# Row-statistic matmuls and the final-norm tail of the last token group, reordered and shared out over the engines

A Trainium2 kernel in Tile, reviewed for correctness before it was run.

## The reference

~~~python
import jax, jax.numpy as jnp
from jax import lax
import numpy as np
D_MODEL = 1024
BATCH = 1
SEQ = 2048
DEPTH = 1
DEC_BATCH = 1
DEC_SEQ = 32
PAST_LEN = 1024
CHUNK = 64
MIX_WIDTH = D_MODEL
SGU_WIDTH = MIX_WIDTH // 2
SGU_GROUPS = 4
SGU_GROUP_DIM = SGU_WIDTH // SGU_GROUPS
SGU_CHUNK = 128
DN_WIDTH = MIX_WIDTH - SGU_WIDTH
DN_HEADS = 4
DN_HEAD_DIM = DN_WIDTH // DN_HEADS
CONV_W = 4
CONV_CH = 3 * DN_WIDTH
D_FF = 4 * D_MODEL
IN_WIDTH = 2 * SGU_WIDTH + CONV_CH + DN_WIDTH + 2 * DN_HEADS
EPS = 1e-6
kernel_name = "hybrid_sgu_gdn_stream_step"
def rmsnorm(x, g):
    xf = x.astype(jnp.float32)
    y = xf * lax.rsqrt(jnp.mean(xf * xf, axis=-1, keepdims=True) + EPS)
    return (y * g.astype(jnp.float32)).astype(x.dtype)
def l2norm(x):
    xf = x.astype(jnp.float32)
    return xf * lax.rsqrt(jnp.sum(xf * xf, axis=-1, keepdims=True) + EPS)
def spatial_gating(u, v, w_s, b_s):
    B, L, _ = u.shape
    P = SGU_CHUNK if L % SGU_CHUNK == 0 else L
    n = L // P
    blk = jnp.arange(P) // CHUNK
    mask = blk[None, :] <= blk[:, None]
    w = jnp.where(mask[None], w_s[:, :P, :P], 0).astype(v.dtype)
    vb = v.reshape(B, n, P, SGU_GROUPS, SGU_GROUP_DIM)
    bias = jnp.swapaxes(b_s[:, :P], 0, 1)[None, None, :, :, None]
    s = jnp.einsum('gpq,bnqgc->bnpgc', w, vb) + bias.astype(v.dtype)
    return u * s.reshape(B, L, SGU_WIDTH)
def causal_conv(x, buf, w):
    L = x.shape[1]
    xp = jnp.concatenate([buf.astype(x.dtype), x], axis=1)
    y = xp[:, 0:L] * w[0]
    for i in range(1, CONV_W):
        y = y + xp[:, i:i + L] * w[i]
    return y, xp[:, -(CONV_W - 1):]
def gated_delta_rule(q, k, v, beta, g, s0):
    B, L, H, Dk = q.shape
    Dv = v.shape[-1]
    C = CHUNK if L % CHUNK == 0 else L
    n = L // C
    def blk(t):
        t = t.reshape((B, n, C, H) + t.shape[3:])
        return jnp.moveaxis(t, 3, 1)
    q, k, v, beta, g = blk(q), blk(k), blk(v), blk(beta), blk(g)
    gc = jnp.cumsum(g, axis=-1)
    diff = gc[..., :, None] - gc[..., None, :]
    idx = jnp.arange(C)
    incl = idx[:, None] >= idx[None, :]
    strict = idx[:, None] > idx[None, :]
    dec_incl = jnp.exp(jnp.where(incl, diff, -jnp.inf))
    dec_strict = jnp.where(strict, dec_incl, 0.0)
    kb = k * beta[..., None]
    a = jnp.einsum('bhnid,bhnjd->bhnij', kb, k) * dec_strict
    lmat = a + jnp.eye(C, dtype=a.dtype)
    rhs = jnp.concatenate([v * beta[..., None], kb * jnp.exp(gc)[..., None]], axis=-1)
    sol = lax.linalg.triangular_solve(lmat, rhs, left_side=True, lower=True, unit_diagonal=True)
    u_c, w_c = sol[..., :Dv], sol[..., Dv:]
    attn = jnp.einsum('bhnid,bhnjd->bhnij', q, k) * dec_incl
    qg = q * jnp.exp(gc)[..., None]
    kg = k * jnp.exp(gc[..., -1:] - gc)[..., None]
    glast = jnp.exp(gc[..., -1])
    xs = (jnp.moveaxis(u_c, 2, 0), jnp.moveaxis(w_c, 2, 0), jnp.moveaxis(attn, 2, 0),
          jnp.moveaxis(qg, 2, 0), jnp.moveaxis(kg, 2, 0), jnp.moveaxis(glast, 2, 0))
    def step(s, inp):
        u_i, w_i, attn_i, qg_i, kg_i, gl_i = inp
        v_new = u_i - jnp.einsum('bhck,bhkv->bhcv', w_i, s)
        o = jnp.einsum('bhck,bhkv->bhcv', qg_i, s) + jnp.einsum('bhij,bhjv->bhiv', attn_i, v_new)
        s = s * gl_i[..., None, None] + jnp.einsum('bhck,bhcv->bhkv', kg_i, v_new)
        return s, o
    s_fin, o = lax.scan(step, s0, xs)
    o = jnp.transpose(o, (1, 0, 3, 2, 4)).reshape(B, L, H, Dv)
    return o, s_fin
def mixer(h, conv_buf, s0, w_in, sgu_norm_g, sgu_w, sgu_b, conv_w, dt_bias, a_log, dn_norm_g, w_out):
    B, L, _ = h.shape
    p = h @ w_in
    o1 = 2 * SGU_WIDTH
    o2 = o1 + CONV_CH
    o3 = o2 + DN_WIDTH
    uv, qkv, z, ab = p[..., :o1], p[..., o1:o2], p[..., o2:o3], p[..., o3:]
    uv = jax.nn.gelu(uv)
    u, v = uv[..., :SGU_WIDTH], uv[..., SGU_WIDTH:]
    v = rmsnorm(v, sgu_norm_g)
    a_out = spatial_gating(u, v, sgu_w, sgu_b)
    qkv, new_buf = causal_conv(qkv, conv_buf, conv_w)
    qkv = jax.nn.silu(qkv).reshape(B, L, 3 * DN_HEADS, DN_HEAD_DIM)
    q = l2norm(qkv[:, :, :DN_HEADS]) * (DN_HEAD_DIM ** -0.5)
    k = l2norm(qkv[:, :, DN_HEADS:2 * DN_HEADS])
    vv = qkv[:, :, 2 * DN_HEADS:].astype(jnp.float32)
    abf = ab.astype(jnp.float32)
    beta = jax.nn.sigmoid(abf[..., :DN_HEADS])
    g = -jnp.exp(a_log.astype(jnp.float32)) * jax.nn.softplus(abf[..., DN_HEADS:] + dt_bias.astype(jnp.float32))
    o, s_new = gated_delta_rule(q, k, vv, beta, g, s0.astype(jnp.float32))
    zf = jax.nn.silu(z.astype(jnp.float32)).reshape(B, L, DN_HEADS, DN_HEAD_DIM)
    b_out = (rmsnorm(o, dn_norm_g) * zf).astype(h.dtype).reshape(B, L, DN_WIDTH)
    out = jnp.concatenate([a_out, b_out], axis=-1) @ w_out
    return out, new_buf, s_new, v
def trunk(x, c, conv_state, delta_state, ada_w, ada_b, norm_mix_g, norm_ffn_g, w_in, sgu_norm_g,
          sgu_w, sgu_b, conv_w, dt_bias, a_log, dn_norm_g, w_out, w_up, w_down, final_norm_g):
    convs, deltas, vrows = [], [], []
    cs = jax.nn.silu(c)
    for l in range(DEPTH):
        mod = (cs @ ada_w[l] + ada_b[l])[:, None, :]
        sh1, sc1, gt1, sh2, sc2, gt2 = jnp.split(mod, 6, axis=-1)
        h = rmsnorm(x, norm_mix_g[l]) * (1 + sc1) + sh1
        m, nb, ns, vr = mixer(h, conv_state[l], delta_state[l], w_in[l], sgu_norm_g[l], sgu_w[l], sgu_b[l],
                              conv_w[l], dt_bias[l], a_log[l], dn_norm_g[l], w_out[l])
        x = x + gt1 * m
        h = rmsnorm(x, norm_ffn_g[l]) * (1 + sc2) + sh2
        x = x + gt2 * (jnp.square(jax.nn.relu(h @ w_up[l])) @ w_down[l])
        convs.append(nb)
        deltas.append(ns.astype(x.dtype))
        vrows.append(vr)
    y = rmsnorm(x, final_norm_g)
    return y, jnp.stack(convs), jnp.stack(deltas), jnp.stack(vrows)
def setup_inputs(seed: int = 0) -> dict:
    key = jax.random.key(seed)
    ks = jax.random.split(key, 24)
    f32 = jnp.float32
    nrm = lambda k, s, sc: jax.random.normal(k, s, f32) * sc
    dt = jnp.exp(jax.random.uniform(ks[15], (DEPTH, DN_HEADS), f32, np.log(1e-3), np.log(1e-1)))
    return {
        "x_prompt": nrm(ks[0], (BATCH, SEQ, D_MODEL), 1.0),
        "x_sample": nrm(ks[1], (DEC_BATCH, DEC_SEQ, D_MODEL), 1.0),
        "c_prompt": nrm(ks[2], (BATCH, D_MODEL), 1.0),
        "c_sample": nrm(ks[3], (DEC_BATCH, D_MODEL), 1.0),
        "state_conv": nrm(ks[4], (DEPTH, DEC_BATCH, CONV_W - 1, CONV_CH), 1.0),
        "state_delta": nrm(ks[5], (DEPTH, DEC_BATCH, DN_HEADS, DN_HEAD_DIM, DN_HEAD_DIM), 0.1),
        "ada_w": nrm(ks[6], (DEPTH, D_MODEL, 6 * D_MODEL), D_MODEL ** -0.5),
        "ada_b": nrm(ks[7], (DEPTH, 6 * D_MODEL), 0.02),
        "norm_mix_g": 1.0 + nrm(ks[8], (DEPTH, D_MODEL), 0.02),
        "norm_ffn_g": 1.0 + nrm(ks[9], (DEPTH, D_MODEL), 0.02),
        "w_in": nrm(ks[10], (DEPTH, D_MODEL, IN_WIDTH), D_MODEL ** -0.5),
        "sgu_norm_g": 1.0 + nrm(ks[11], (DEPTH, SGU_WIDTH), 0.02),
        "sgu_w": nrm(ks[12], (DEPTH, SGU_GROUPS, SGU_CHUNK, SGU_CHUNK), SGU_CHUNK ** -0.5),
        "sgu_b": nrm(ks[13], (DEPTH, SGU_GROUPS, SGU_CHUNK), 0.02),
        "conv_w": nrm(ks[14], (DEPTH, CONV_W, CONV_CH), CONV_W ** -0.5),
        "dt_bias": dt + jnp.log(-jnp.expm1(-dt)),
        "a_log": jnp.log(jax.random.uniform(ks[16], (DEPTH, DN_HEADS), f32, 1.0, 16.0)),
        "dn_norm_g": 1.0 + nrm(ks[17], (DEPTH, DN_HEAD_DIM), 0.02),
        "w_out": nrm(ks[18], (DEPTH, MIX_WIDTH, D_MODEL), MIX_WIDTH ** -0.5),
        "w_up": nrm(ks[19], (DEPTH, D_MODEL, D_FF), D_MODEL ** -0.5),
        "w_down": nrm(ks[20], (DEPTH, D_FF, D_MODEL), D_FF ** -0.5),
        "final_norm_g": 1.0 + nrm(ks[21], (D_MODEL,), 0.02),
    }
def reference(x_prompt, x_sample, c_prompt, c_sample, state_conv, state_delta, ada_w, ada_b, norm_mix_g,
              norm_ffn_g, w_in, sgu_norm_g, sgu_w, sgu_b, conv_w, dt_bias, a_log, dn_norm_g, w_out, w_up,
              w_down, final_norm_g):
    conv0 = jnp.zeros((DEPTH, x_prompt.shape[0], CONV_W - 1, CONV_CH), x_prompt.dtype)
    delta0 = jnp.zeros((DEPTH, x_prompt.shape[0], DN_HEADS, DN_HEAD_DIM, DN_HEAD_DIM), jnp.float32)
    y_prompt, prompt_conv, prompt_delta, _ = trunk(
        x_prompt, c_prompt, conv0, delta0, ada_w, ada_b, norm_mix_g, norm_ffn_g, w_in, sgu_norm_g,
        sgu_w, sgu_b, conv_w, dt_bias, a_log, dn_norm_g, w_out, w_up, w_down, final_norm_g)
    y_sample, sample_conv, sample_delta, sample_sgu_v = trunk(
        x_sample, c_sample, state_conv, state_delta, ada_w, ada_b, norm_mix_g, norm_ffn_g, w_in, sgu_norm_g,
        sgu_w, sgu_b, conv_w, dt_bias, a_log, dn_norm_g, w_out, w_up, w_down, final_norm_g)
    return (y_prompt, y_sample, prompt_conv, prompt_delta, sample_conv, sample_delta, sample_sgu_v)
_drawn_inputs = setup_inputs
def setup_inputs(seed=0):
    import zlib
    import numpy as np
    out = dict(_drawn_inputs(seed))
    spreads = {}
    factors = {'norm_ffn_g': 3.59, 'sgu_b': 7.951, 'dn_norm_g': 8.0, 'final_norm_g': 2.803}
    for name, (base, spread) in spreads.items():
        noise = np.random.default_rng([zlib.crc32(name.encode()), seed]).standard_normal(out[name].shape)
        drawn = base * np.exp(spread * noise) if base else spread * noise
        out[name] = __import__('jax').numpy.asarray(drawn.astype(out[name].dtype))
    for name, factor in factors.items():
        out[name] = (out[name] * factor).astype(out[name].dtype)
    return out
~~~

## The kernel before

This version passed the check below.

Parts that the change does not touch are left out, as marked.

~~~python
import heapq
import numpy as np
import concourse.bass as bass
import concourse.tile as tile
from concourse import mybir
F32 = mybir.dt.float32
F32R = mybir.dt.float32r
AF = mybir.ActivationFunctionType
ALU = mybir.AluOpType
ET = mybir.EngineType
PSUM = bass.MemoryType.PSUM
DRAM = bass.MemoryType.DRAM
P = 128
D = 1024
KT = 8
NP_ = 2048
NS = 32
T = NP_ + NS
H = 4
EPS = 1e-6
NEG = -1.0e30
GROUPS = [[(0, 512), (512, 512)], [(0, 400), (400, 400), (800, 256)]]
T0 = [0, 1024]
TW = [1024, 1056]
CHUNKS = [list(range(0, 8)), list(range(8, 17))]
WZ = 260
GB = [348, 348, 344]
FT = [0, 696, 1392]
G = 348
NB = 3
SETTLE = 6
SLABW = 8 * WZ
NC_ = 17
SLOT = 1056
HALF = 528
NSLOT = 28
PE, DVE, ACT, POOL, DMA, NONE = range(6)
TABLES = {AF.Silu: "silu", AF.Gelu_apprx_tanh: "gelu", AF.Exp: "exp", AF.Ln: "ln"}
DMA_LATENCY = 3500
LATENCY = {(PE, DVE): 230, (PE, ACT): 230, (PE, POOL): 230, (DVE, PE): 380, (DVE, DVE): 130, (DVE, ACT): 160,
           (DVE, POOL): 190, (DVE, DMA): 150, (ACT, PE): 370, (ACT, DVE): 175, (ACT, ACT): 180, (ACT, POOL): 210,
           (ACT, DMA): 150, (POOL, PE): 390, (POOL, DVE): 100, (POOL, ACT): 130, (POOL, POOL): 130, (POOL, DMA): 100}
PORT = 100
CHAIN, INV, LOCAL, EVAC, GEMM, IDLE = range(6)
ORDER = [list(range(10)), [0, 2, 3, 4, 5, 6, 7, 1, 8, 9]]
# ... lines 46 to 148 left out
class Program:
    def __init__(self):
        self.ops = []
        self.prio = EVAC
    def at(self, prio):
        prog = self
        class At:
# ... lines 156 to 178 left out
    def schedule(self):
# ... lines 180 to 190 left out
        def release(i, t):
# ... lines 192 to 194 left out
            else:
                heapq.heappush(wait[o.eng], (t, i))
        def finish(i, start, end):
            o = ops[i]
            o.start = start
# ... lines 200 to 214 left out
        while True:
            best = None
            for e in range(5):
# ... lines 218 to 223 left out
                if wait[e]:
                    at, i = wait[e][0]
                    at = max(free[e], at, shared if ops[i].port else 0.0)
                    t = at if t is None else min(t, at)
# ... lines 228 to 231 left out
            t, e = best
            while wait[e] and wait[e][0][0] <= t:
                i = heapq.heappop(wait[e])[1]
                heapq.heappush(ready[e][ops[i].port], key[i])
# ... lines 236 to 257 left out
class Kern:
    def __init__(self, tc, i, o):
        self.tc, self.nc, self.i, self.o = tc, tc.nc, i, o
        self.p = Program()
    def act(self, out, in_, func, scale=None, bias=None, accum=None):
        nc = self.nc
        c = (52 if in_.whole else 94) + 0.833 * out.n
# ... lines 265 to 273 left out
    def tt(self, out, a, b, op, eng=DVE):
# ... lines 275 to 282 left out
        self.p.op(eng, c, lambda: e.tensor_tensor(out=R(out), in0=R(a), in1=R(b), op=op), [out], [a, b])
    def stt(self, out, a, s, b, op0, op1):
        nc = self.nc
        c = 68 + 1.042 * out.n + (62 if isinstance(s, View) else 0)
# ... lines 287 to 309 left out
    def dma(self, out, in_, n=None):
# ... lines 311 to 314 left out
        self.p.op(DMA, max(500, x), lambda: nc.sync.dma_start(out=R(out), in_=R(in_)), [out], [in_], lat=DMA_LATENCY + min(0, x - 500))
    def mms(self, calls, cost):
        nc = self.nc
        def fn():
# ... lines 319 to 331 left out
    def sbuf(self, name, shape, dtype=F32):
        t = self.per.tile(list(shape), dtype, name=name)
        return Mem(int(np.prod(shape[1:]))).view(0, shape, lambda: t)
    def dram(self, name, shape, dtype=F32):
        t = self.dr.tile(list(shape), dtype, name=name)
        return Mem(int(np.prod(shape[1:])), shape[0]).view(0, shape, lambda: t)
    def slot(self, s, lo, shape):
# ... lines 339 to 341 left out
        def real():
            x = box["t"][: shape[0], lo : lo + n]
            if len(shape) == 3:
                x = x.rearrange("p (a b) -> p a b", a=shape[1])
            if len(shape) == 4:
                x = x.rearrange("p (a b c) -> p a b c", a=shape[1], b=shape[2])
            return x
        return box["m"].view(lo, shape, real)
    def era(self, s, dtype):
        box = self.slots[s]
        def fn():
            box["t"] = self.slp.tile([P, SLOT], dtype, tag=f"s{s}", name=f"s{s}")
        self.p.op(NONE, 0.0, fn, [box["m"].view(0, (P, SLOT), None)], [])
    def bank(self, tag):
        ring = self.banks[tag]
        b = ring.pop(0)
        ring.append(b)
        cell = {}
        def fn():
            cell["t"] = self.psp.tile([P, 512], F32, tag=f"b{b}", name=f"{tag}{b}")
# ... lines 362 to 367 left out
    def new(self, tag, shape=None):
        r = self.rings[tag]
        s, lo = r.pop(0)
        r.append((s, lo))
        return self.slot(s, lo, shape or self.rshape[tag])
    def half(self, tag, w=512):
        return self.new(tag, (P, w))
    def slab(self, src, n):
# ... lines 376 to 378 left out
        def fn():
            cell["h"] = self.slabs.tile([P, SLABW], F32R, tag=f"wh{k}", name="wh")
            cell["l"] = self.slabs.tile([P, SLABW], F32R, tag=f"wl{k}", name="wl")
# ... lines 382 to 385 left out
        for e in range(2):
            s = slice(e * n // 2, (e + 1) * n // 2)
            raw = raws[0][:, : n // 2]
            raws.append(raws.pop(0))
            self.dma(raw, src[:, s])
            self.act(wh[:, s], raw, AF.Copy)
            self.tt(wl[:, s], raw, wh[:, s].f32(), ALU.subtract)
        return wh, wl
# ... lines 394 to 407 left out
    def run(self):
        tc, nc = self.tc, self.nc
        engines = {ET.PE, ET.DVE, ET.Activation, ET.Pool, ET.SP}
        with (
            tc.tile_pool(name="per", bufs=1) as self.per,
            tc.tile_pool(name="slabs", bufs=1, reuse_waits="tile") as self.slabs,
            tc.tile_pool(name="slots", bufs=1, reuse_waits="tile") as self.slp,
            tc.tile_pool(name="dram", bufs=1, space=DRAM) as self.dr,
            tc.tile_pool(name="ps", bufs=1, space=PSUM) as self.psp,
# ... lines 417 to 424 left out
    def setup(self):
# ... lines 426 to 428 left out
        self.modc = sb("modc", [P, 6, KT, 2])
        self.nrm = sb("nrm", [P, 3, KT])
        self.a1 = sb("a1", [P, KT, 2])
        self.a2 = sb("a2", [P, KT, 2])
        self.ident = sb("ident", [P, P])
        self.ones = sb("ones", [P, P])
        self.mhalf = sb("mhalf", [P, 4])
        self.rcol = [sb(f"rcol{k}", [P, 4]) for k in range(2)]
# ... lines 437 to 477 left out
        self.mask = sl(14, 512, (P, P))
        for n, ring in enumerate(("sml", "smc", "smv")):
            rg(ring, [(14, 640 + 48 * n + 16 * e) for e in range(3)], (P, 16))
        self.wsT = sl(15, 0, (P, H, P))
# ... lines 482 to 527 left out
    def startup(self):
        i, c = self.i, self.dma
        c(self.craw, i["cT"])
        self.act(self.cs, self.craw, AF.Silu)
        self.fill(self.ones, 1.0, DVE)
        self.fill(self.mhalf, -0.5, DVE)
        xr = [[8, 9, 10, 11], [4, 5, 7, 12]]
# ... lines 535 to 537 left out
        def stats(g):
            acc = row[g]
            self.act(acc, x[g][0], AF.Square)
            for k in range(1, KT):
                sq = self.half("E")
                self.act(sq, x[g][k], AF.Square)
                self.tt(acc, acc, sq, ALU.add, DVE if g == 0 or k % 2 else POOL)
            self.rms_row([acc], 512, acc)
        load(0)
        k1 = self.slot(13, 512, (P, 248))
        c(k1, i["k1"])
        self.adab = k1[:, :96].re("p (j k q) -> p j k q", j=6, k=KT)
        self.cp(self.nrm, k1[:, 96:120].re("p (n k) -> p n k", n=3))
        self.cp(self.ident, k1[:, 120:248])
        stats(0)
# ... lines 553 to 572 left out
    def consts(self):
        i = self.i
        ld = lambda v, src: self.dma(v, src, 4 * int(np.prod(v.shape)))
        bc = lambda v, n: self.dma(v, i[n].partition_broadcast(P))
        with self.p.at(GEMM):
            ld(self.wsT, i["wsT"])
            self.fill(self.wsT[64:128, :, 0:64], 0.0)
# ... lines 580 to 604 left out
    def ada_first(self, f, ps):
        ws = []
        for e in range(2):
            w = self.new("ada")
            self.dma(w, self.i["ada0"][f, :, 1024 * e : 1024 * e + 1024])
            ws.append(w)
        for e in range(2):
            self.mms([(ps[32 * s : 32 * s + 2, :256], self.cs[:, 4 * e + s, :], ws[e][:, 256 * s : 256 * s + 256],
                       dict(start=(e == 0), stop=(e == 1), tile_position=(0, 32 * s), skip_group_check=True))
                      for s in range(4)], 480)
        ar = self.arow[:, 256 * (f % 2) : 256 * (f % 2) + 256]
        self.act(ar, ps[:, :256], AF.Copy)
        for e in range(2):
            self.tr(ps[:, 256 + 128 * e : 384 + 128 * e], ar[:, 128 * e : 128 * e + 128], self.ident)
        m = self.modc[:, 0:2, f]
        for s in range(4):
            part = ps[:, 256:512].re("p (e s r) -> p e s r", e=2, s=4)[:, :, s, 0:2]
            self.tt(m, part, self.adab[:, 0:2, f] if s == 0 else m, ALU.add)
        self.ts(self.a1[:, f], m[:, 1], 1.0, ALU.add, self.nrm[:, 0, f : f + 1], ALU.mult)
    def ada(self, j, tag, bank):
        ps = self.bank(bank)
        self.fill(ps, 0.0, DVE)
        for k2 in range(0, KT, 2):
            calls = []
            for k in (k2, k2 + 1):
                ws = []
                for e in range(2):
                    w = self.new(tag)
                    self.dma(w, self.i["adaw"][j - 1, k, :, 1024 * e : 1024 * e + 1024])
                    ws.append(w)
                calls += [(ps[32 * s : 32 * s + 2, :], self.cs[:, k, :], ws[s // 2][:, 512 * (s % 2) : 512 * (s % 2) + 512],
                           dict(start=(k == 0), stop=(k == KT - 1), tile_position=(0, 32 * s), skip_group_check=True))
                          for s in range(4)]
            self.mms(calls, 1750)
        self.act(self.arow, ps, AF.Copy)
        pt = self.bank(bank)
        for b in range(4):
            self.tr(pt[:, 128 * b : 128 * b + 128], self.arow[:, 128 * b : 128 * b + 128], self.ident)
        sel = pt.re("p (b s r) -> p b s r", b=4, s=4)[:, :, :, 0:2]
        v = lambda t: t[:, 2 * j : 2 * j + 2].re("p e (f b) q -> p b (e f) q", f=2)
        for b in range(4):
            self.tt(v(self.modc)[:, b], sel[:, b], v(self.adab)[:, b], ALU.add)
    def scale_col(self, out, kind, n):
        for q in range(2):
            self.stt(out[:, :, q], self.modc[:, kind, :, q], 1.0, self.nrm[:, n, :], ALU.add, ALU.mult)
    def rms_row(self, acc, w, out):
        ps = self.bank("M")
        pieces = [min(e, w - P) for e in range(0, w, P)]
        n = len(pieces)
        calls = []
        for c, e in enumerate(pieces):
            for b, a in enumerate(acc):
                calls.append((ps[:, c : c + 1], a[:, e : e + P], self.ones[:, 0:1],
                              dict(start=(b == 0), stop=(b == len(acc) - 1))))
        self.mms(calls, 230 * len(calls))
        r = self.rcol[0]
        self.rcol.append(self.rcol.pop(0))
        self.ts(r[:, :n], ps[:, :n], 1.0 / D, ALU.mult, EPS, ALU.add)
        self.tt(r[:, :n], r[:, :n], self.mhalf[:, :n], ALU.pow, POOL)
        pr = self.bank("M")
        for c, e in enumerate(pieces):
            self.tr(pr[:, e : e + P], r[:, c : c + 1].bc((P, P)), self.ident)
        if out is None:
            return pr[:, :w]
        self.act(out, pr[:, :w], AF.Copy)
        return out
    def rsqrt_small(self, r, m):
        p, n = m.shape
        self.tt(r, m, self.mhalf[:p, :n], ALU.pow, POOL)
    def x_src(self, hf):
        return lambda k, o, w: self.i["xT"][k, :, T0[hf] + o : T0[hf] + o + w]
    def x_stats(self, hf):
        for g, (o, w) in enumerate(GROUPS[hf]):
            acc = self.xacc[:, :w]
            for k in range(KT):
                x = self.half("E", w)
                self.dma(x, self.x_src(hf)(k, o, w))
                if k == 0:
                    self.act(acc, x, AF.Square)
                else:
                    self.act(x, x, AF.Square)
                    self.tt(acc, acc, x, ALU.add, POOL)
            self.rms_row([acc], w, acc)
            for k in range(KT):
                x = self.half("E", w)
                self.dma(x, self.x_src(hf)(k, o, w))
                self.h_value(hf, g, k, x, acc, self.a1, 0)
                self.dma(self.h1_d[k][:, o : o + w], x)
    def h_tile(self, hf, g, k, x, r, a, kind):
        o, w = GROUPS[hf][g]
        bh, bl = self.BH[k][:, o : o + w], self.BL[k][:, o : o + w]
        self.h_value(hf, g, k, x, r, a, kind)
        self.split(bh, bl, x)
    def split(self, bh, bl, x, eng=DVE):
        self.act(bh, x, AF.Copy)
        self.tt(bl, x, bh.f32(), ALU.subtract, eng)
    def h_value(self, hf, g, k, x, r, a, kind):
        self.tt(x, x, r, ALU.mult, POOL if k % 3 == 2 else DVE)
        for so, sw, q in segs(hf, g):
            s = slice(so, so + sw)
            c, b = a[:, k, q : q + 1], self.modc[:, kind, k, q : q + 1]
            if k % 4 == 1 and not kind:
                self.ts(x[:, s], x[:, s], c, ALU.mult, b, ALU.add, POOL)
            elif kind or k % 4 == 3:
                self.act(x[:, s], x[:, s], AF.Identity, scale=c, bias=b)
            else:
                self.ts(x[:, s], x[:, s], c, ALU.mult, b, ALU.add)
# ... lines 712 to 724 left out
    def mixers(self):
        for hf in range(2):
            self.v_stage(hf)
            with self.p.at(CHAIN):
                self.gates(hf)
            fm = ["k0", "q0", "v0", "k1", "q1", "v1", "k2", "q2", "v2", "k3", "q3", "v3"]
            have, due = 0, []
            for s in ORDER[hf][:8]:
                wh, wl = self.next_slab()
                if hf == 0 and s == 2:
                    self.x_stats(1)
                for m in range(2):
                    if s < 2:
                        for g in range(1 - hf, len(GROUPS[hf])):
                            self.z_out(hf, g, 2 * s + m, self.gemm(hf, g, wh, wl, m))
                        have += 1
                    else:
                        name = fm[2 * (s - 2) + m]
                        self.qkv_tile(hf, name, wh, wl, m)
                        if name[0] == "v":
                            self.delta(hf, int(name[1]))
                            due.append(int(name[1]))
                    while due and due[0] < have:
                        with self.p.at(CHAIN):
                            self.delta_chain(hf, due.pop(0))
            self.u_stage(hf)
            if hf == 0:
                for g in range(len(GROUPS[1])):
                    self.load_group(1, g, self.h1_d)
        for q in range(2):
            self.dma(self.o["conv"][q], self.cvo[:, q])
        for hf in range(2):
            for g in range(len(GROUPS[hf])):
                self.load_group(hf, g, self.mix_d[hf])
            if hf == 0:
# ... lines 760 to 765 left out
    def tok_mm(self, ps, c, hf, wh, wl, n):
# ... lines 767 to 770 left out
        for k in range(KT):
            hh, hl = self.BH[k][:, t0 : t0 + w], self.BL[k][:, t0 : t0 + w]
            out = ps[:w, :n]
            self.mms([(out, hh, wv[:, k], dict(start=(k == 0), stop=False)), (out, hl, wv[:, k], dict(start=False, stop=False)),
                      (out, hh, lv[:, k], dict(start=False, stop=(k == KT - 1)))], 3 * (0.443 * n + 5))
    def gemm_k(self, ps, wh, wl, m, hf, g, k):
        o, w = GROUPS[hf][g]
        n = slice(256 * k + 128 * m, 256 * k + 128 * m + 128)
        with self.p.at(GEMM):
            self.mm3(ps, wh[:, n], wl[:, n], self.BH[k][:, o : o + w], self.BL[k][:, o : o + w], k == 0, k == KT - 1)
    def gemm(self, hf, g, wh, wl, m):
# ... lines 782 to 785 left out
    def v_stage(self, hf):
# ... lines 787 to 793 left out
        cs = CHUNKS[hf]
        for part, chunks in enumerate((cs[:4], cs[4:])):
            va = [self.v_tile(hf, c, 0, *first) for c in chunks]
            if part == 1:
# ... lines 798 to 800 left out
    def v_tile(self, hf, c, s, wh, wl):
        _, w = self.chunk(c)
        ps = self.bank("g")
        with self.p.at(GEMM):
            self.tok_mm(ps, c, hf, wh, wl, WZ)
        self.cp(self.ab[:w, s, c, :], ps[:w, 256:260])
# ... lines 807 to 810 left out
    def gate_tile(self, c, vg):
# ... lines 812 to 817 left out
        for e in range(2):
            self.stt(vg[e][:w], vg[e][:w], r, self.sgug[:w, 256 * e : 256 * e + 256], ALU.mult, ALU.mult)
            if c == 16:
                self.dma(self.o["sv"][:, 256 * e : 256 * e + 256], vg[e][:w])
        pt = self.bank("M")
        with self.p.at(LOCAL):
            for g in range(H):
                self.mm(pt[:, g * w : g * w + w], vg[g // 2][:w, 128 * (g % 2) : 128 * (g % 2) + 128], self.wsT[:w, g, :w])
# ... lines 826 to 830 left out
    def gates(self, hf):
        cs = slice(CHUNKS[hf][0], CHUNKS[hf][-1] + 1)
        n = len(CHUNKS[hf])
        tm = lambda: self.new("gt")[:, :, :n]
        b = self.ab[:, 0, cs].re("p c h -> p h c")
        a = self.ab[:, 1, cs].re("p c h -> p h c")
        e = tm()
        self.act(e, b, AF.Exp, scale=-1.0)
        self.ts(e, e, 1.0, ALU.add)
        nc = self.nc
# ... lines 841 to 846 left out
        ab = tm()
        self.stt(ab, x, -1.0, x, ALU.mult, ALU.max)
        self.act(ab, ab, AF.Exp, scale=-1.0)
        if hf == 0:
            self.act(self.nea, self.alog, AF.Exp)
            self.ts(self.nea, self.nea, -1.0, ALU.mult)
        self.ts(ab, ab, 1.0, ALU.add)
        self.act(ab, ab, AF.Ln)
        self.stt(x, x, 0.0, ab, ALU.max, ALU.add)
        gd = self.g[:, :, cs]
        for h in range(H):
# ... lines 858 to 865 left out
        self.mm(ps[:, : H * n], self.triu, gp)
        self.mm(ps[:, 64 : 64 + H * n], self.ones, gp)
        self.cp(gp, ps[:, : H * n])
        gl = tm()
# ... lines 870 to 885 left out
    def qkv_tile(self, hf, name, wh, wl, m):
# ... lines 887 to 889 left out
        cw = lambda t: self.convw[:, ct, t : t + 1]
        for g, (o, w) in enumerate(GROUPS[hf]):
            ps = self.gemm(hf, g, wh, wl, m)
            raw, y, yo = self.new("raw"), self.half("y", w), self.half("yo", w)
            sg = segs(hf, g)
            sw = sg[0][1]
            self.act(raw[:, 3 : 3 + w], ps, AF.Copy)
            self.cp(raw[:, 0:3], self.halo[:, ct], POOL)
            self.act(y, ps, AF.Identity, scale=cw(3))
            last = raw[:, sw : sw + 3]
            self.cp(self.halo[:, ct], last, POOL)
            for t in range(3):
                self.stt(y[:, :sw], raw[:, t : t + sw], cw(t), y[:, :sw], ALU.mult, ALU.add)
            if len(sg) == 2:
                self.cp(self.cvo[:, 0, ct], last, POOL)
                self.cp(self.cvo[:, 1, ct], raw[:, w : w + 3], POOL)
                self.cp(raw[:, sw : sw + 3], self.sconv[:, ct], POOL)
                for t in range(3):
                    self.stt(y[:, sw:], raw[:, sw + t : sw + t + NS], cw(t), y[:, sw:], ALU.mult, ALU.add)
            self.act(yo, y, AF.Silu)
            self.dma(dst[:, T0[hf] + o : T0[hf] + o + w], yo)
    def batches(self, hf):
        return [(b, [2 * b, 2 * b + 1]) for b in (range(0, 4) if hf == 0 else range(4, 8))] + ([(8, [16])] if hf else [])
    def delta(self, hf, h):
        nb = self.new("nb")
        with self.p.at(LOCAL):
            self.delta_local(hf, h, nb)
        with self.p.at(INV):
            self.delta_inv(hf, h, nb)
    def delta_local(self, hf, h, nb):
        c0 = CHUNKS[hf][0]
        nch = len(CHUNKS[hf])
        dm = nb[:, :1024]
        gcd = self.gc_d[hf]
        self.dma(dm, gcd[nch * h : nch * h + 8].re("r c -> (r c)").pbc(P))
        for e in range(8):
            s = slice(e * P, e * P + P)
            self.stt(dm[:, s], dm[:, s], self.gc[:, h, c0 + e : c0 + e + 1], self.mask, ALU.subtract, ALU.add)
        self.act(dm, dm, AF.Exp)
        if hf == 1:
            dms = nb[:NS, 1024:]
            self.dma(dms, gcd[nch * h + 8, :NS].pbc(NS))
            self.stt(dms, dms, self.gc[:32, h, 16:17], self.mask[:32, :32], ALU.subtract, ALU.add)
            self.act(dms, dms, AF.Exp)
        for b, cl in self.batches(hf):
            n = len(cl)
            t0, w = self.chunk(cl[0])
            W = n * w
# ... lines 938 to 951 left out
            for x in range(2):
                for e in range(n):
                    o = 256 * x + 128 * e
                    jk = self.new("jk")
                    self.act(jk[:w], pt[:w, o : o + 128], AF.Square, accum=ss[:w, n * x + e : n * x + e + 1])
            for e, c in enumerate(cl):
                self.act(pk[:w, 1, 128 * e : 128 * e + 128], pt[:w, 128 * e : 128 * e + 128], AF.Copy, scale=self.ekg[:w, h, c : c + 1])
            self.ts(ss[:w, : 2 * n], ss[:w, : 2 * n], EPS, ALU.add)
            self.rsqrt_small(rr[:w, : 2 * n], ss[:w, : 2 * n])
# ... lines 961 to 993 left out
    def delta_inv(self, hf, h, nb):
# ... lines 995 to 997 left out
        M = nb[:, :1024].re("p (c i) -> p c i", c=8)
# ... lines 999 to 1082 left out
    def delta_chain(self, hf, h):
        c0 = CHUNKS[hf][0]
        nch = len(CHUNKS[hf])
        S = self.S[h]
        bat = self.batches(hf)
        def load(b, cl):
            n = len(cl)
            t0, w = self.chunk(cl[0])
            W = n * w
# ... lines 1092 to 1101 left out
        for bi in range(len(bat)):
# ... lines 1103 to 1105 left out
            if n == 1:
                self.dma(self.o["dp"][h], S)
                S = self.Ss
# ... lines 1109 to 1141 left out
    def delta_out(self, hf, h, cl, of, so, f, t1):
        n = len(cl)
        t0, w = self.chunk(cl[0])
        W = n * w
# ... lines 1146 to 1197 left out
    def ffn_places(self):
# ... lines 1199 to 1203 left out
        self.spare = e
    def piece(self, tag, b):
        return self.new(tag, (P, GB[b]))
    def fsegs(self, b, g):
# ... lines 1208 to 1212 left out
    def h2_values(self, b):
# ... lines 1214 to 1216 left out
        for k in range(4):
            h = []
            for kk in (k, k + 4):
                for g in range(2):
                    x = self.piece("fe", b)
                    self.dma(x, self.x2_d[kk][:, self.span(b, g)])
                    self.tt(x, x, r[g], ALU.mult, POOL if g else DVE)
                    for so, sw, q in self.fsegs(b, g):
                        ss = slice(so, so + sw)
                        self.act(x[:, ss], x[:, ss], AF.Identity, scale=self.a2[:, kk, q : q + 1], bias=self.modc[:, 3, kk, q : q + 1])
                    h.append(x)
            b11, b12, b21, b22 = h
            put = lambda i, x: self.dma(self.th_d[b % 2][i][:, k, : GB[b]], x)
            put(0, b11)
            t1 = self.piece("fe", b)
            self.tt(t1, b12, b11, ALU.subtract)
            put(2, t1)
# ... lines 1234 to 1236 left out
            put(5, b22)
            t2 = self.piece("fe", b)
            self.tt(t2, b22, t1, ALU.subtract)
            put(1, t2)
            self.tt(t1, b21, t2, ALU.subtract)
            put(6, t1)
    def h2_load(self, b):
        w = slice(0, GB[b])
        for i in range(7):
            for k in range(4):
                x = self.piece("fe", b)
                self.dma(x, self.th_d[b % 2][i][:, k, w])
                hi, lo = self.hp[i][k]
                self.split(hi[:, w], lo[:, w], x, POOL if b > 1 and k % 2 else DVE)
    def turn(self, ring):
        x = ring.pop(0)
        ring.append(x)
        return x
    def raw(self, ring, src):
# ... lines 1256 to 1271 left out
    def up_weights(self, b, s):
# ... lines 1273 to 1283 left out
        self.tt(a21, a11, a21, ALU.subtract, POOL)
        out.append(self.operand(wr, a21, su[2]))
        self.tt(s2, a12, s2, ALU.subtract, POOL)
        out.append(self.operand(wr, s2, su[3]))
        return out + [self.operand(wr, a12), self.operand(wr, a22)]
    def down_weights(self, b, u):
# ... lines 1290 to 1311 left out
    def feed_forward(self):
        sl = self.slot
        cell = {}
        def fn():
            for k in range(2):
                cell[k] = [self.slabs.tile([P, SLABW], F32R, tag=f"w{x}{k}", name=f"w{x}") for x in "hl"]
# ... lines 1318 to 1332 left out
        two = lambda s: [sl(s, 512 * e, (P, 512)) for e in range(2)]
        self.wr.append(tuple(two(5)))
        self.raws = two(0) + two(1) + two(8) + [self.raw1[0][:, 512 * e : 512 * e + 512] for e in range(2)]
        a = [sl(s, G * e, (P, G)) for s in (12, 13, 14, 15, 16) for e in range(3)] + [sl(*self.spare[0], (P, G))]
        self.acc = [a[2 * m : 2 * m + 2] for m in range(KT)]
        self.fbanks = list(range(8))
        self.h2_load(0)
        def up(b, s, ops):
            self.ffn_up(b, s, self.up_weights(b, s), ops)
            if s == 8 and b < NB - 1:
                self.h2_values(b + 1)
            if s == 15 and b < NB - 1:
                self.h2_load(b + 1)
        for b in range(NB):
# ... lines 1347 to 1349 left out
            for q in range(8):
                if q == SETTLE:
                    self.settle(b)
                then = {}
                for u, _ in enumerate(self.ffn_last(b, q, ops) if self.plain(b, q) else self.ffn_down(b, q, ops)):
                    if q < 7:
                        up(b, 2 * q + 2 + u, then)
# ... lines 1357 to 1363 left out
    def ffn_up(self, b, s, w, ops):
# ... lines 1365 to 1367 left out
        def product(n, i, ps, start):
            for k in range(4):
                c = slice(128 * k, 128 * k + 128)
                hi, lo = self.hp[i][k]
                with self.p.at(GEMM):
                    self.mm3(ps[1], w[n][0][:, c], w[n][1][:, c], hi[:, width], lo[:, width], start and k == 0, k == 3, skip_group_check=True)
        def place(m, g):
            return self.piece("fr", b) if e else self.keep[g][m]
        def finish(m, g, t, src=None):
            self.act(t, t if src is None else src, AF.Relu)
            self.act(t, t, AF.Square)
            self.hidden(b, s, m, g, t, ops)
        if s % 2 == 0:
            self.keep = [[self.piece("fk", b) for _ in range(2)] for _ in range(2)]
        else:
            for m in range(2):
# ... lines 1384 to 1391 left out
        W = take()
        product(0, 0, W, True)
        p1 = self.piece("fp", b)
        self.act(p1, W[1], AF.Copy)
        Z = take()
        product(1, 1, Z, True)
        u2 = self.piece("fu", b)
        self.tt(u2, Z[1], p1, ALU.add)
        self.give(Z)
        X = take()
        product(2, 2, X, True)
        v5 = self.piece("fv", b)
        self.tt(v5, X[1], u2, ALU.add)
        Y = take()
# ... lines 1406 to 1441 left out
    def settle(self, b):
        for m in range(KT):
            for g in range(2):
                a, x = self.acc[m][g], self.piece("fe", b)
                self.dma(x, self.x2_d[m][:, self.span(b, g)])
                for so, sw, q in self.fsegs(b, g):
                    ss = slice(so, so + sw)
                    self.stt(a[:, ss], a[:, ss], self.modc[:, 5, m, q : q + 1], x[:, ss], ALU.mult, ALU.add)
    def add(self, b, q, m, g, ps, first=False, last=False):
        a = self.acc[m][g]
        if q == 0 and first:
            self.act(a[:, : GB[b]], ps, AF.Copy)
        elif q < SETTLE:
            self.tt(a[:, : GB[b]], ps, a[:, : GB[b]], ALU.add)
        else:
            for so, sw, c in self.fsegs(b, g):
                ss = slice(so, so + sw)
                self.stt(a[:, ss], ps[:, ss], self.modc[:, 5, m, c : c + 1], a[:, ss], ALU.mult, ALU.add)
        if q == 7 and last:
            self.square(b, m, g)
    def ffn_down(self, b, q, ops):
        w = [self.down_weights(b, 2 * q + u) for u in range(2)]
        pair = lambda: [self.take(GB[b]) for _ in range(2)]
        def product(name, ps, start, wu):
            wh, wl = next(wu)
            for j in range(2):
                for k in range(2):
                    c = slice(256 * k + 128 * j, 256 * k + 128 * j + 128)
                    with self.p.at(GEMM):
                        self.mm3(ps[j][1], wh[:, c], wl[:, c], *ops[name][k], start and k == 0, k == 1, skip_group_check=True)
        def add(ps, ms, g, first=False, last=False):
            for j, m in enumerate(ms):
                self.add(b, q, m, g, ps[j][1], first, last)
        for u in range(2):
# ... lines 1476 to 1487 left out
            add(B3, lo, 0, last=True)
            self.give(*B3)
            product("T1", B1, False, w[u])
            add(B1, hi, 1, last=True)
            product("T4", B2, False, w[u])
            add(B2, hi, 0, last=True)
            self.give(*B2)
            product("B22", B1, False, w[u])
            add(B1, lo, 1, first=True, last=True)
            self.give(*B1)
            if q == 7 and u == 1:
                for g in range(2):
                    self.final(b, g, self.ssq[g][1:])
            yield
    def ffn_last(self, b, q, ops):
        w = {}
        for g, u in ((0, 0), (0, 1), (1, 0), (1, 1)):
            if u not in w:
                w[u] = [self.operand(self.wr, self.raw(self.raws, self.i["w_d"][2 * q + u, x])) for x in range(4)]
            for i in range(2):
                for j in range(2):
                    m = 4 * i + 2 * u + j
                    ps = self.take(GB[b])
                    for e in range(2):
                        wh, wl = w[u][2 * i + e]
                        for k in range(2):
                            c = slice(256 * k + 128 * j, 256 * k + 128 * j + 128)
                            with self.p.at(GEMM):
                                self.mm3(ps[1], wh[:, c], wl[:, c], *ops[(e, g)][k], e == k == 0, e == k == 1)
                    self.add(b, q, m, g, ps[1], last=True)
                    self.give(ps)
            if u == 1:
                self.final(b, g, self.ssq[g][1:])
        yield
    def square(self, b, m, g):
        end = (b, g) == (NB - 1, 1)
        a = self.acc[m][g][:, : GB[b]]
        if self.ssq[g] is None or self.ssq[g][0] != b:
            sa = self.piece("fs", b)
            self.ssq[g] = [b, sa]
            self.act(sa, a, AF.Square)
            return
        x = self.piece("fp" if end and m == 7 else "fx", b)
        self.act(x, a, AF.Square)
        sa = self.ssq[g][1]
        if end and m in (6, 7):
            self.ssq[g].append(x)
        else:
            self.tt(sa, sa, x, ALU.add, DVE if end else POOL)
    def final(self, b, g, sq):
        w, ts = GB[b], self.span(b, g)
        end = (b, g) == (NB - 1, 1)
        r = self.rms_row(sq, w, None if end else sq[0])
        for m in range(KT):
            a, n = self.acc[m][g][:, :w], self.nrm[:, 2, m : m + 1]
            with self.p.at(GEMM):
                if end:
                    if m % 2 == 0:
                        y = self.slot((25, 26, 22, 23)[m // 2], 0, (P, 2, w))
                    self.stt(y[:, m % 2], a, n, r, ALU.mult, ALU.mult)
                    if m % 2:
                        self.dma(self.o["yT"][m - 1 : m + 1, :, ts].rearrange("m p t -> p m t"), y)
                    continue
                if m % 2 == 0 and (b < NB - 1 or m < 6):
                    self.tt(a, a, r, ALU.mult, POOL)
                    self.act(a, a, AF.Copy, scale=n)
                else:
                    self.stt(a, a, n, r, ALU.mult, ALU.mult)
                with self.p.at(LOCAL):
                    self.dma(self.o["yT"][m, :, ts], a)
def layout(x_prompt, x_sample, c_prompt, c_sample, state_conv, state_delta, ada_w, ada_b, norm_mix_g, norm_ffn_g,
           w_in, sgu_norm_g, sgu_w, sgu_b, conv_w, dt_bias, a_log, dn_norm_g, w_out, w_up, w_down, final_norm_g):
    ac = np.ascontiguousarray
    a = {}
    a["xT"] = np.concatenate([x_prompt[0], x_sample[0]], 0).T.reshape(KT, P, T)
    a["cT"] = np.stack([c_prompt[0], c_sample[0]], -1).reshape(KT, P, 2).transpose(1, 0, 2)
    a["ada0"] = ada_w[0][:, :2048].reshape(KT, P, 2, KT, P).transpose(3, 1, 0, 2, 4).reshape(KT, P, 2048)
    a["adaw"] = ada_w[0][:, 2048:].reshape(KT, P, 2, 2048).transpose(2, 0, 1, 3)
    col = lambda v: v.reshape(-1, P).T
    norms = [col(g) for g in (norm_mix_g[0], norm_ffn_g[0], final_norm_g)]
    a["k1"] = np.concatenate([np.repeat(col(ada_b[0]), 2, 1)] + norms + [np.eye(P, dtype=np.float32)], 1)
    w = w_in[0]
    u, v, q, k, vv, z, ab = (w[:, s:e] for s, e in (
        (0, 512), (512, 1024), (1024, 1536), (1536, 2048), (2048, 2560), (2560, 3072), (3072, 3080)))
    lay = lambda m: m.reshape(KT, P, -1).transpose(1, 0, 2).reshape(P, -1)
    a["w_v"] = np.stack([lay(np.concatenate([v[:, 256 * s : 256 * s + 256], ab[:, 4 * s : 4 * s + 4]], 1)) for s in range(2)])
    hd = lambda m, h: m[:, 128 * h : 128 * h + 128]
    cols = [hd(z, h) for h in range(H)] + [hd(m, h) for h in range(H) for m in (k, q, vv)] + [hd(u, g) for g in range(4)]
    a["w_b"] = np.stack([lay(np.concatenate(cols[2 * s : 2 * s + 2], 1)) for s in range(10)])
    a["w_o"] = np.stack([lay(w_out[0][:, 256 * s : 256 * s + 256]) for s in range(4)])
    a["w_u"] = w_up[0].reshape(2, 4, P, 16, 2, P).transpose(3, 4, 0, 2, 1, 5).reshape(16, 4, P, 512)
    a["w_d"] = w_down[0].reshape(8, 2, 2, P, 2, 2, 2, P).transpose(0, 5, 4, 1, 3, 2, 6, 7).reshape(16, 4, P, 512)
    a["convw"] = conv_w[0].reshape(4, 12, P).transpose(2, 1, 0)
    a["sconv"] = state_conv[0, 0].reshape(3, 12, P).transpose(2, 1, 0)
    a["wsT"] = sgu_w[0].transpose(2, 0, 1)
    a["sgub"] = sgu_b[0].reshape(-1)
    a["sgug"] = sgu_norm_g[0]
    a["dngc"] = dn_norm_g[0].reshape(P, 1)
    a["dtb"] = dt_bias[0]
    a["alog"] = a_log[0]
    a["s0"] = state_delta[0, 0]
    a["triu"] = np.triu(np.ones((P, P), np.float32))
    a["mask"] = np.where(np.triu(np.ones((P, P), bool)), 0.0, NEG).astype(np.float32)
    a["eye16"] = np.eye(16, dtype=np.float32).reshape(-1)
    return {n: ac(t) for n, t in a.items()}
OUTS = {"yT": (KT, P, T), "conv": (2, P, 12, 3), "dp": (H, P, P), "ds": (H, P, P), "sv": (NS, 512)}
# ... lines 1594 to 1601 left out
def kernel(**inputs):
# ... lines 1603 to 1606 left out
    aps = {n: nc.dram_tensor(n, a.shape, mybir.dt.from_np(a.dtype), kind="ExternalInput").ap() for n, a in arrays.items()}
    aps.update({n: nc.dram_tensor(n, s, F32, kind="ExternalOutput").ap() for n, s in OUTS.items()})
    with tile.TileContext(nc) as tc:
        body(tc, **aps)
    r = run_bass_kernel_spmd(nc, [arrays], core_ids=[0])
    return unlayout({n: np.asarray(r.results[0][n]) for n in OUTS})
~~~

## The change

The change shortens the end of the kernel, where the last token group waits for its RMS statistic before it can be scaled and stored. `rms_row` now issues one batch of matmuls per partial sum of squares, so that the batch for the large sum `sa` can run while the squares for `m` 6 and 7 are still being made. The odd tiles 1, 3 and 5 are multiplied by the final norm gain ahead of time in `square`. `final` copies the row scale to SBUF as `rs`, so that GpSimd can finish those tiles beside VectorE.

~~~diff
--- before.py
+++ after.py
@@ -650,14 +650,12 @@
     def rms_row(self, acc, w, out):
         ps = self.bank("M")
         pieces = [min(e, w - P) for e in range(0, w, P)]
         n = len(pieces)
-        calls = []
-        for c, e in enumerate(pieces):
-            for b, a in enumerate(acc):
-                calls.append((ps[:, c : c + 1], a[:, e : e + P], self.ones[:, 0:1],
-                              dict(start=(b == 0), stop=(b == len(acc) - 1))))
-        self.mms(calls, 230 * len(calls))
+        for b, a in enumerate(acc):
+            self.mms([(ps[:, c : c + 1], a[:, e : e + P], self.ones[:, 0:1],
+                       dict(start=(b == 0), stop=(b == len(acc) - 1), skip_group_check=len(acc) > 1))
+                      for c, e in enumerate(pieces)], 230 * n)
         r = self.rcol[0]
         self.rcol.append(self.rcol.pop(0))
         self.ts(r[:, :n], ps[:, :n], 1.0 / D, ALU.mult, EPS, ALU.add)
         self.tt(r[:, :n], r[:, :n], self.mhalf[:, :n], ALU.pow, POOL)
@@ -1529,23 +1527,32 @@
             return
         x = self.piece("fp" if end and m == 7 else "fx", b)
         self.act(x, a, AF.Square)
         sa = self.ssq[g][1]
+        if end and m in (1, 3, 5):
+            self.act(a, a, AF.Copy, scale=self.nrm[:, 2, m : m + 1])
         if end and m in (6, 7):
             self.ssq[g].append(x)
         else:
             self.tt(sa, sa, x, ALU.add, DVE if end else POOL)
     def final(self, b, g, sq):
         w, ts = GB[b], self.span(b, g)
         end = (b, g) == (NB - 1, 1)
         r = self.rms_row(sq, w, None if end else sq[0])
+        if end:
+            rs = self.piece("fs", b)
+            with self.p.at(GEMM):
+                self.act(rs, r, AF.Copy)
         for m in range(KT):
             a, n = self.acc[m][g][:, :w], self.nrm[:, 2, m : m + 1]
             with self.p.at(GEMM):
                 if end:
                     if m % 2 == 0:
                         y = self.slot((25, 26, 22, 23)[m // 2], 0, (P, 2, w))
-                    self.stt(y[:, m % 2], a, n, r, ALU.mult, ALU.mult)
+                    if m % 2 and m < 6:
+                        self.tt(y[:, 1], a, rs, ALU.mult, POOL)
+                    else:
+                        self.stt(y[:, m % 2], a, n, r, ALU.mult, ALU.mult)
                     if m % 2:
                         self.dma(self.o["yT"][m - 1 : m + 1, :, ts].rearrange("m p t -> p m t"), y)
                     continue
                 if m % 2 == 0 and (b < NB - 1 or m < 6):
~~~

## The check

The check is the build for the chip, then a run in the instruction-level simulator with its race detector on. The run must end, and the outputs must be finite and agree with the reference within bounds. The ways it can end:

A. it passes
B. a data race: two accesses to the same memory (SBUF, PSUM or DRAM) that nothing orders, a PSUM bank conflict among them
C. a semaphore race: a wait that different increments can meet, or an increment or clear that is not ordered with a wait and can change what the wait sees
D. deadlock or hang: instructions wait on each other for ever, whether the build finds the cycle, the simulator stops, or the run times out
E. NaN or inf turns up in an output or on the way
F. wrong values: finite, but they differ from the reference by more than the check allows
G. a read of memory that was never written or still holds another tile's data, or an access out of bounds
H. the build refuses the kernel: no space, an operand or instruction that the hardware rules do not allow, or a check of the builder such as low-precision accumulation
I. the chip stops the program with an error

## The review, before the run

**PSUM accumulation in `rms_row` (highest risk).** The old loop had columns outside and partial sums inside. Each one-column group in `ps` opened, accumulated and closed before the next column's `start`. The new loop has `for b, a in enumerate(acc)` outside, and every column is started in the first batch.

All columns `ps[:, c : c + 1]` lie in one bank, and each output covers 128 partitions, so all four quadrants. The Trainium skill's page on PSUM says that a starting matmul clears the written-bits of the whole 2 KiB bank over the quadrants it writes. A later matmul without start overwrites wherever the bit is clear.

With `len(acc) == 1` every matmul is a complete group, so nothing changes for those calls. Three entries occur in the last group: `square` appends `x` for `m in (6, 7)`, so `self.ssq[g][1:]` is `[sa, x6, x7]`.

For w = 344, `pieces` is [0, 128, 216], so n = 3. The trace is:
- b = 0: column 0 starts. Column 1 starts and clears column 0's bit. Column 2 starts and clears the bits of columns 0 and 1. The data stay; only column 2's bit is set.
- b = 1: columns 0 and 1 have clear bits, so x6 overwrites `sa`'s sum. Column 2 accumulates.
- b = 2: all bits are set, so all three columns add x7.

Columns 0 and 1 therefore hold the squares of m = 6 and 7 only, and the six tiles summed in `sa` are lost. With features of similar size the mean square is about a quarter of its true value, and the `pow` with -0.5 gives a scale about 2 times too large.

The transposes go in order, and piece 216 overwrites columns 216 to 255 with right values. Columns 0 to 215 of the group stay wrong. With `FT[2]` = 1392 and a second group starting at 1392 + 344 = 1736, those are tokens 1736 to 1951 of `y_prompt`. That is 216 of 2048 rows at roughly double size, a relative error near 0.3 over that output. The sample tokens fall in the correct piece.

`skip_group_check=len(acc) > 1` switches off the group check on exactly these calls and does not alter the bits. `ada_first` also interleaves started groups in one bank, but at `ps[32 * s : 32 * s + 2]`, which is a separate quadrant each. It gives no cover here.

**Order of the split batches.** The three `mms` write the same `ps` columns and run on one engine, so they stay in order. The reader `self.ts(r[:, :n], ps[:, :n], ...)` follows the last batch. Every column has been written, so no unwritten read or NaN arises.

**In-place scaling in `square`.** `self.act(x, a, AF.Square)` reads `a` before `self.act(a, a, AF.Copy, scale=...)` overwrites it. In `ffn_last` the order of m is 0, 1, 4, 5, 2, 3, 6, 7, so m = 0 takes the early return and tiles 1, 3 and 5 reach the scaling once each. `final` uses exactly `m % 2 and m < 6` for the product without `n`, so the gain is applied once.

**`rs` from the `fs` ring.** If the ring has two entries, `rs` takes the one that served g = 0, whose readers were emitted earlier in `final(b, 0)`. If it landed on `sa` instead, `sa`'s matmuls have already been consumed by the statistic from which `rs` comes. Both are tracked dependencies.

**Engines and bank sharing.** GpSimd reads `a` and `rs`, both in SBUF, and never PSUM. ScalarE's read of `r` and VectorE's `stt` reads share a bank, and Tile orders same-bank accesses. The `y` slots and stores are unchanged, and each store reads both halves of its `y`.

**Deadlock, space.** No new pool or tag appears. The batches only free the first matmuls to start earlier, so no cyclic wait is visible.

The least trusted place is the loop order in `rms_row` with three accumulators. The remaining doubt is whether the simulator clears bits over the whole bank.

Chances: A 7%, B 2%, C 1%, D 1%, E 1%, F 83%, G 1%, H 3%, I 1%.

Forecast: F

## The result

The version gave wrong values.

~~~text
output 0 (1, 2048, 1024): relative error 3.203e-01 (under 2e-2 is asked for); farthest at (0, 1931, 612): 62.01250457763672 for 30.627607345581055
output 1 (1, 32, 1024): relative error 2.882e-06 (under 2e-2 is asked for); farthest at (0, 8, 490): 0.2688145339488983 for 0.26873213052749634
output 2 (1, 1, 3, 1536): relative error 6.294e-07 (under 2e-2 is asked for); farthest at (0, 0, 1, 1056): -3.4620227813720703 for -3.462026834487915
output 3 (1, 1, 4, 128, 128): relative error 2.999e-06 (under 2e-2 is asked for); farthest at (0, 0, 3, 38, 67): 0.4544057548046112 for 0.4543991684913635
output 4 (1, 1, 3, 1536): relative error 5.896e-07 (under 2e-2 is asked for); farthest at (0, 0, 2, 240): -1.6069859266281128 for -1.6069823503494263
output 5 (1, 1, 4, 128, 128): relative error 2.952e-06 (under 2e-2 is asked for); farthest at (0, 0, 3, 27, 82): 0.4533967077732086 for 0.45339325070381165
output 6 (1, 1, 32, 512): relative error 7.262e-07 (under 2e-2 is asked for); farthest at (0, 0, 26, 285): 5.292013645172119 for 5.291993618011475
~~~

## The repair

A later version passed the same check. Against the failing version:

~~~diff
--- before.py
+++ after.py
@@ -647,19 +647,19 @@
     def scale_col(self, out, kind, n):
         for q in range(2):
             self.stt(out[:, :, q], self.modc[:, kind, :, q], 1.0, self.nrm[:, n, :], ALU.add, ALU.mult)
     def rms_row(self, acc, w, out):
         ps = self.bank("M")
         pieces = [min(e, w - P) for e in range(0, w, P)]
         n = len(pieces)
         for b, a in enumerate(acc):
             self.mms([(ps[:, c : c + 1], a[:, e : e + P], self.ones[:, 0:1],
-                       dict(start=(b == 0), stop=(b == len(acc) - 1), skip_group_check=len(acc) > 1))
+                       dict(start=(b == c == 0), stop=(b == len(acc) - 1 and c == n - 1), skip_group_check=len(acc) > 1))
                       for c, e in enumerate(pieces)], 230 * n)
         r = self.rcol[0]
         self.rcol.append(self.rcol.pop(0))
         self.ts(r[:, :n], ps[:, :n], 1.0 / D, ALU.mult, EPS, ALU.add)
         self.tt(r[:, :n], r[:, :n], self.mhalf[:, :n], ALU.pow, POOL)
         pr = self.bank("M")
         for c, e in enumerate(pieces):
             self.tr(pr[:, e : e + P], r[:, c : c + 1].bc((P, P)), self.ident)
         if out is None:
~~~

## Why

The fault is the pairing of the new loop order in `rms_row` with an unchanged start rule. The outer loop is now `for b, a in enumerate(acc):`, the columns run inside it, and `start=(b == 0)` puts a start on every column of the first batch.

All columns `ps[:, c : c + 1]` lie in one PSUM bank, and each matmul writes 128 partitions, so all four quadrants. A start clears the written-bits of the whole bank in the quadrants it writes and leaves the data that it does not itself write. The old code finished each column's sum before the next column's start, so the clearing did no harm.

In the printed code only the last token group passes more than one partial sum, because `square` appends `x` under `if end and m in (6, 7):`. There `sq` is `[sa, x6, x7]` and w is 344, so `pieces` is [0, 128, 216]:

- **Batch b = 0:** the start on column 1 clears column 0's bit, and the start on column 2 clears the bits of columns 0 and 1. Only column 2's bit is left set.
- **Batch b = 1:** columns 0 and 1 have clear bits, so x6 overwrites the sum of `sa`. Column 2 adds.
- **Batch b = 2:** all bits are set and x7 is added everywhere.

Columns 0 and 1 keep two of eight feature tiles, about a quarter of the sum. The -0.5 power then gives a scale about 2 times too large. The farthest element reads 62.01 for 30.63, a ratio of 2.02.

The place agrees too. `FT[2]` is 1392 and each group is 344 wide, so the group starts at token 1736. Columns 0 and 1 govern offsets 0 to 215, tokens 1736 to 1951, because piece 216 later overwrites its overlap with piece 128. Token 1931 is offset 195. If 216 of 2048 rows are doubled, a root-sum-square relative error is near sqrt(216/2048) = 0.325; the tool reports 0.3203.

The sample tokens are offsets 312 to 343 of the same group, under the intact column 2. Output 1 is right to 2.9e-06, which speaks against a fault in the whole group or in its scaling.

The repair changes one line. `start=(b == c == 0)` clears the bank once, at the first matmul of the call. The first writes to columns 1 and 2 then find clear bits and overwrite, and every later batch finds set bits and adds. This cures the cause.

The new `stop` goes with the single group. The skill page says the last-matmul flag has no observable effect on hardware, so by that rule it is not what restores the sums.

`skip_group_check=len(acc) > 1` is in both versions, so it is neither fault nor cure. The early gain in `square`, the copy `rs` and the GpSimd products in `final` are not in the repair's diff, and the repaired version passed with them.

The written-bits and the per-row errors are not printed, and the error metric is not defined above. Whether the failing version would have been refused without `skip_group_check` was not run.

## On a chip

The same wrong rows should appear on a trn2 chip, with no error raised. The Trainium skill's PSUM page reports as measured that a starting matmul clears the bits of its whole bank over the quadrants it writes, and that a later non-starting matmul overwrites where the bit is clear. No run on a chip is shown.

## The review in hindsight

The review was right in letter, cause and size. The deciding step was to follow the bits column by column: "Column 2 starts and clears the bits of columns 0 and 1." From that it derived a factor of about 2, tokens 1736 to 1951, an error near 0.3 and unharmed sample tokens, and the tool output is consistent with each of these.

It also refused two false comforts. It noted that `skip_group_check` "does not alter the bits", and that the interleaved starts in `ada_first` use a separate quadrant each.

Its stated doubt, whether the simulator clears over the whole bank, is answered by the size and place of the error. The conditional remark on the `fs` ring was left open because the ring's size is not printed; the repaired version kept that line and passed.

## What to carry to other kernels

When loops around accumulating matmuls are exchanged, list the starts in issue order for each PSUM bank and quadrant and carry the written-bits through by hand. Disjoint columns do not protect an open sum: a start on one column makes the next non-starting matmul on the other columns of that bank and quadrant overwrite. If several sums in one bank and quadrant must stay open together and their matmuls use a start, check that the start is on the first matmul issued there and on no later one, that every quadrant the sums use is covered by such a start, and that the sums use disjoint columns. Treat a skipped group check as a reason to do this trace, since the skip does not change what the start clears.
